# A change to a kernel

A Trainium2 kernel in Tile. Each change is traced through the code before it is run; then its result is given, and at the end why.

## The inputs

From the reference program:

~~~python
D_MODEL = 1024
BATCH = 1
SEQ = 1024
DEPTH = 1
GRID_W = 64
CTX_LEN = 256
EPS = 1e-6
DA_HEADS = 4
DA_D = 64
DA_DV = 2 * DA_D
ROPE_AXIS_DIM = DA_D // 2
ROPE_THETA = 10000.0
Q_BLOCK = 128
GDN_HEADS = 4
GDN_DK = 128
GDN_DV = 128
CONV_K = 3
CHUNK = 64
N_EXPERTS = 16
EXPERT_FF = 1024
CAP_FACTOR = 2
DA_QK = DA_HEADS * 2 * DA_D
DA_V = DA_HEADS * DA_DV
GDN_QK = GDN_HEADS * GDN_DK
GDN_V = GDN_HEADS * GDN_DV
GDN_QKV = 2 * GDN_QK + GDN_V
GDN_AB = 2 * 2 * GDN_HEADS
D_MIX = DA_V + GDN_V
IN_SPLIT_POINTS = (DA_QK, 2 * DA_QK, 2 * DA_QK + DA_V, 2 * DA_QK + DA_V + GDN_QKV, 2 * DA_QK + DA_V + GDN_QKV + GDN_V)
IN_COLS = 2 * DA_QK + DA_V + GDN_QKV + GDN_V + GDN_AB
SSM_WIDTH = D_MODEL // 2
SSM_GROUP = 16
SSM_GROUPS = SSM_WIDTH // SSM_GROUP
SSM_STATE = 64
N_HEADS = 8
HEAD_DIM = 64
ATTN_WIDTH = N_HEADS * HEAD_DIM
KV_DIM = HEAD_DIM
IDX_HEADS = 4
IDX_DIM = 64
INDEX_TOPK = 256
N_BRANCH = 2
D_FF = -(-8 * D_MODEL // (3 * 256)) * 256
RMS_EPS = 1e-6
DT_MIN = 1e-3
def setup_inputs(seed=0):
    out = dict(first_inputs(seed))
    for name, value in second_inputs(seed + 1).items():
        if name != "x":
            out[name + "_2"] = value
    return out
def setup_inputs(seed=0):
    import zlib
    import numpy as np
    out = dict(_drawn_inputs(seed))
    spreads = {}
    factors = {'b_mod': 3.756,
     'norm1_g': 3.579,
     'gdn_norm_g': 4.614,
     'lam_q1': 6.201,
     'lam_k1': 2.882,
     'lam_q2': 8.0,
     'lam_k2': 5.76,
     'da_subln_g': 4.333,
     'norm2_g': 4.183,
     'norm1_g_2': 5.786,
     'A_re_2': 64.0,
     'A_im_2': 33.184,
     'log_dt_2': 35.656,
     'B_re_2': 47.48,
     'B_im_2': 47.736,
     'C_re_2': 45.928,
     'C_im_2': 47.12,
     'b_glu_2': 48.995,
     'q_norm_g_2': 8.0,
     'k_norm_g_2': 8.0,
     'idx_k_norm_g_2': 8.0,
     'norm2_g_2': 3.576}
    for name, (base, spread) in spreads.items():
        noise = np.random.default_rng([zlib.crc32(name.encode()), seed]).standard_normal(out[name].shape)
        drawn = base * np.exp(spread * noise) if base else spread * noise
        out[name] = jnp.asarray(drawn.astype(out[name].dtype))
    for name, factor in factors.items():
        out[name] = (out[name] * factor).astype(out[name].dtype)
    return out
~~~

## The kernel

This version passes the check below. Parts that the changes do not touch are left out, as marked.

~~~python
import math
from contextlib import ExitStack
import numpy as np
import concourse.bass as bass
import concourse.tile as tile
from concourse import mybir
from concourse.masks import make_identity
F32 = mybir.dt.float32
F32R = mybir.dt.float32r
BF = mybir.dt.bfloat16
I32 = mybir.dt.int32
U32 = mybir.dt.uint32
# ... lines 13 to 15 left out
PSUM = bass.MemoryType.PSUM
DRAM = bass.MemoryType.DRAM
D = 1024
L = 1024
# ... lines 20 to 24 left out
class Ctx:
    def __init__(self, tc, I, out):
        self.tc, self.nc, self.I, self.out = tc, tc.nc, I, out
        self.pjb = None
        self.sub = self.nc.vector.tensor_sub
    def pool(self, es, name, bufs=1, space=None, side=None):
# ... lines 31 to 36 left out
    def mm(self, out, lhsT, rhs, start, stop):
        self.nc.tensor.matmul(out, lhsT, rhs, start=start, stop=stop, skip_group_check=True)
    def mm3(self, out, a, b, start, stop):
        self.mm(out, a[0], b[0], start, False)
        self.mm(out, a[0], b[1], False, False)
        self.mm(out, a[1], b[0], False, stop)
    def split(self, h, l, src):
        self.nc.scalar.activation(h, src, AF.Copy)
        self.nc.vector.tensor_sub(l, src, h.bitcast(F32))
    def wunit(self, src, kt, n):
        nc = self.nc
        raw = self.wraw.tile([128, kt, n], F32, name="wraw")
        nc.sync.dma_start(raw, src)
        h = self.wh.tile([128, kt, n], F32R, name="wh")
        l = self.wh.tile([128, kt, n], F32R, name="wl")
        nc.scalar.activation(h, raw, AF.Copy)
        self.sub(l, raw, h.bitcast(F32))
        return h, l
    def wblock(self, w, c0, n, per=4):
# ... lines 56 to 64 left out
    def rstd(self, pool, out, ss, n, width, scale, eps=EPS):
        t = pool.tile([128, n], F32, name="rstd_t")
        self.nc.vector.tensor_scalar(t, ss, scale, eps, op0=ALU.mult, op1=ALU.add)
        self.nc.gpsimd.tensor_tensor(out, t, self.mhalf[:, 0:1].to_broadcast([128, n]), op=ALU.pow)
def setup(K, cst):
    nc, I = K.nc, K.I
    K.ident = cst.tile([128, 128], F32, name="ident")
    make_identity(nc, K.ident)
    K.mhalf = cst.tile([128, 1], F32, name="mhalf")
    nc.vector.memset(K.mhalf, -0.5)
    K.ones = cst.tile([128, 128], F32, name="ones")
    nc.vector.memset(K.ones, 1.0)
    K.epsc = cst.tile([128, 1], F32, name="epsc")
    nc.vector.memset(K.epsc, EPS)
    K.iotap = cst.tile([128, 1], F32, name="iotap")
    nc.gpsimd.iota(K.iotap, pattern=[[0, 1]], base=0, channel_multiplier=1, allow_small_or_imprecise_dtypes=True)
    K.iota1 = cst.tile([128, 128], F32, name="iota1")
    nc.gpsimd.iota(K.iota1, pattern=[[1, 128]], base=1, channel_multiplier=0, allow_small_or_imprecise_dtypes=True)
    st = cst.tile([128, 128], F32, name="vecstage")
    nc.gpsimd.memset(st, 0.0)
    K.col = {}
# ... lines 86 to 90 left out
        K.col[name] = (r, n)
# ... lines 92 to 95 left out
        K.col[name] = (r, 8)
        r += 8
    K.nrows = r
# ... lines 99 to 101 left out
        K.col[name] = (r, 1)
        r += 1
    assert r <= 128
    K.vst = st
    K.vec = cst.tile([128, 128], F32, name="vec")
def vcol(K, name, i=0, n=1):
    r, _ = K.col[name]
    return K.vec[:, r + i:r + i + n]
def mod_set(K, s, ps, modsb, tag):
    nc = K.nc
    q = ps.tile([128, 512], F32, name="modps", tag=tag)
    for k in range(8):
        for h in range(2):
# ... lines 115 to 118 left out
            for i in range(2):
                j = 2 * h + i
                K.mm(q[32 * j:32 * j + 32, :], K.sct[:, k, :], w[:, i * 512:(i + 1) * 512], k == 0, k == 7)
    nc.scalar.activation(modsb, q, AF.Copy)
def stage_norm1(K, cst, hp):
    nc, I, tc = K.nc, K.I, K.tc
    K.hh = hp.tile([128, 8, NT], F32R, name="hh")
    K.hl = hp.tile([128, 8, NT], F32R, name="hl")
    with ExitStack() as s:
        wk = K.pool(s, "n1w", 2)
# ... lines 129 to 133 left out
        K.sct = cst.tile([128, 8, 32], F32, name="sct")
# ... lines 135 to 143 left out
        S = cst.tile([128, 2, 8], F32, name="modS")
        B = cst.tile([128, 2, 8], F32, name="modB")
        mv = mt.rearrange("p b (j r) -> p j b r", r=32)
        for c in range(2):
            nc.vector.tensor_add(md[:, c, :].rearrange("p (j b) -> p j b", b=4), mv[:, :, :, c],
                                 vcol(K, "b_mod", 0, 16).rearrange("p (j b) -> p j b", b=4))
            nc.vector.scalar_tensor_tensor(S[:, c, :], md[:, c, 8:16], 1.0, vcol(K, "norm1_g", 0, 8),
                                           op0=ALU.add, op1=ALU.mult)
            nc.vector.tensor_copy(B[:, c, :], md[:, c, 0:8])
        for c0, n in CHUNKS:
            xs = []
            for t in range(c0 // 128, (c0 + n) // 128):
# ... lines 156 to 164 left out
                xs.append(x)
            cc = 1 if c0 == 0 else 0
            for k in range(8):
# ... lines 168 to 171 left out
                nc.scalar.activation(ht[:, :n], tp[:, :n], AF.Identity, bias=B[:, cc, k:k + 1], scale=S[:, cc, k:k + 1])
# ... lines 173 to 181 left out
def proj_N(K, ps, w, t, n):
    q = ps.tile([128, 512], F32, name="pj", bufs=K.pjb)
    s = slice(t * 128, (t + 1) * 128)
# ... lines 185 to 187 left out
def bc4(ap):
    return ap.unsqueeze(2).to_broadcast([128, 4, 128])
def gdn_scalars(K, gs, wk, ps, w):
    nc, I = K.nc, K.I
# ... lines 192 to 204 left out
    nc.scalar.activation(e, e, AF.Exp, scale=-1.0)
# ... lines 206 to 210 left out
    K.g = g
    tp = K.ga.tile([128, 512], F32, name="ga")
# ... lines 213 to 215 left out
    K.tri = []
    for d in range(2):
# ... lines 218 to 222 left out
        K.tri.append(m)
    cp = K.ga.tile([128, 512], F32, name="ga")
    G = cp[:, 0:80].rearrange("p (t c) -> p t c", c=8)
    for d in range(2):
        K.mm(cp[:, 40 * d:40 * d + 40], K.tri[d], g[:, :, 4 * d:4 * d + 4], True, True)
    K.mm(cp[:, 80:160], K.ones, g[:, :, 0:8], True, True)
    G = gs.tile([128, 2, 10, 4], F32, name="G")
    GL = gs.tile([128, 2, 10, 4], F32, name="GL")
    nc.vector.tensor_copy(G, cp[:, 0:80].rearrange("p (d t c) -> p d t c", d=2, c=4))
    nc.vector.tensor_copy(GL, cp[:, 80:160].rearrange("p (t d c) -> p d t c", d=2, c=4))
    K.nG = gs.tile([128, 2, 10, 4], F32, name="nG")
    nc.vector.tensor_scalar(K.nG, G, -1.0, None, op0=ALU.mult)
    K.nGb = gs.tile([128, 2, 10, 4], F32, name="nGb")
    for d in range(2):
        nc.vector.tensor_add(K.nGb[:, d], K.nG[:, d], g[:, :, 8 + 4 * d:12 + 4 * d])
    K.rq = gs.tile([128, 8, 4], F32, name="rq")
    K.identr = gs.tile([128, 128], F32R, name="identr")
    nc.vector.tensor_copy(K.identr, K.ident)
    K.mask = []
    for d in range(2):
# ... lines 243 to 245 left out
        K.mask.append(m.rearrange("p h i -> p (h i)"))
    kds = gs.tile([128, 2, 10, 4], F32, name="kds")
    nc.vector.tensor_sub(kds, GL, G)
    nc.scalar.activation(kds, kds, AF.Exp)
    nc.scalar.activation(G, G, AF.Exp)
# ... lines 251 to 254 left out
    K.eG, K.glb, K.kds, K.beta = G, GL, kds, beta
def gdn_conv(K, wk, ps, w, blk, dst):
    nc = K.nc
    for h in range(4):
# ... lines 259 to 263 left out
        for c0, n in (LAT if blk == 0 else CHUNKS):
            q = proj_T(K, ps, w, h * 128, 128, c0, n)
            o = c0 + (1 if c0 < LC else 2)
            nc.scalar.activation(raw[:, o:o + n], q[:, :n], AF.Copy)
# ... lines 268 to 273 left out
        nc.scalar.activation(o, raw[:, s + 1:s + 1 + N], AF.Copy, scale=cw[1])
# ... lines 275 to 289 left out
def gdn_prep(K, wk, t):
    nc = K.nc
    s = slice(t * 128, (t + 1) * 128)
    lat = t >= 2
    kr = wk.tile([128, 4, 128], F32, name="kr", bufs=2)
    vt = wk.tile([128, 4, 128], F32, name="vt")
    nc.sync.dma_start(kr, K.kTd[:, :, s])
    nc.sync.dma_start(vt, K.vTd[:, :, s])
    tp = K.ga.tile([128, 4, 128], F32, name="ga")
    for h in range(4):
        nc.tensor.transpose(tp[:, h], kr[:, h], K.ident)
# ... lines 301 to 303 left out
    kn = wk.tile([128, 4, 128], F32, name="kn", bufs=2)
    nc.vector.tensor_mul(kn, tp, bc4(rk))
    nc.sync.dma_start(K.ktk[t], kn)
    tp = K.ga.tile([128, 4, 128], F32, name="ga")
    for h in range(4):
        nc.tensor.transpose(tp[:, h], kn[:, h], K.ident)
    kt = wk.tile([128, 4, 128], F32, name="kt", bufs=2)
    nc.scalar.activation(kt, tp, AF.Copy)
    tp = K.ga.tile([128, 4, 128], F32, name="ga")
    for h in range(4):
        nc.tensor.transpose(tp[:, h], vt[:, h], K.ident)
    vn = wk.tile([128, 4, 128], F32, name="vn")
    nc.scalar.activation(vn, tp, AF.Copy)
    nc.sync.dma_start(K.vtk[t], vn)
    kk = K.ga.tile([128, 4, 128], F32, name="ga")
    for h in range(4):
        K.mm(kk[:, h], kt[:, h], kt[:, h], True, True)
    kks = wk.tile([128, 4, 128], F32, name="kks", bufs=2)
    nc.scalar.activation(kks, kk, AF.Copy)
    if lat:
        qt = wk.tile([128, 4, 128], F32, name="qt", bufs=2)
        nc.sync.dma_start(qt, K.qTd[:, :, (t - 2) * 128:(t - 1) * 128])
        tp = K.ga.tile([128, 4, 128], F32, name="ga")
# ... lines 327 to 330 left out
        qk = K.ga.tile([128, 4, 128], F32, name="ga")
        for h in range(4):
            K.mm(qk[:, h], kt[:, h], qt[:, h], True, True)
        qks = wk.tile([128, 4, 128], F32, name="qks", bufs=2)
        nc.scalar.activation(qks, qk, AF.Copy)
    for d in range(2):
        gr = K.ga.tile([128, 4, 128], F32, name="ga")
        for h in range(4):
            K.mm(gr[:, h], K.g[:, t, 4 * d + h:4 * d + h + 1].to_broadcast([128, 128]), K.tri[d], h == 0, True)
        if lat:
            eg = wk.tile([128, 4, 128], F32, name="eg", bufs=2)
            nc.scalar.activation(eg, gr, AF.Exp)
            nc.gpsimd.tensor_mul(eg, eg, qt)
            nc.sync.dma_start(K.Qd[d, t - 2], eg)
        K.mm(gr.rearrange("p h i -> p (h i)"), K.identr, K.mask[d], False, True)
        e1 = wk.tile([128, 4, 128], F32, name="e1", bufs=2)
        if lat:
            for h in range(4):
                nc.scalar.activation(e1[:, h], gr[:, h], AF.Exp, bias=K.nG[:, d, t, h:h + 1])
            nc.vector.tensor_mul(e1, e1, qks)
            nc.sync.dma_start(K.Qk[d, t - 2], e1)
            e1 = wk.tile([128, 4, 128], F32, name="e1", bufs=2)
        for h in range(4):
            nc.scalar.activation(e1[:, h], gr[:, h], AF.Exp, bias=K.nGb[:, d, t, h:h + 1])
        nc.vector.tensor_mul(e1, e1, kks)
        nc.sync.dma_start(K.Ad[d, t].rearrange("h j i -> j h i"), e1)
def gdn_invert(K, wk, t0s, nt):
    nc = K.nc
    nu = nt * 4
    a = wk.tile([128, 32, 32], F32, name="ia")
    if nu < 16:
        nc.gpsimd.memset(a, 0.0)
    for d in range(2):
        for b in range(4):
            p0 = d * 64 + b * 16
            for i in range(nt):
                t = t0s[d] + i
                nc.sync.dma_start(a[p0 + i * 4:p0 + i * 4 + 4], K.Ad[d, t, :, b * 32:(b + 1) * 32, b * 32:(b + 1) * 32])
    m = wk.tile([128, 32, 32], F32, name="im")
    nc.vector.tensor_scalar(m[0:64], a[0:64], -1.0, None, op0=ALU.mult)
    nc.vector.tensor_scalar(m[64:128], a[64:128].rearrange("p j i -> p i j"), -1.0, None, op0=ALU.mult)
    x = wk.tile([128, 32, 32], F32, name="ix")
    nc.gpsimd.memset(x, 0.0)
    nc.gpsimd.memset(x.rearrange("p j i -> p (j i)")[:, 0:1024:33], 1.0)
    tmp = a
    for j in range(31, 0, -1):
        w = 32 - j
        nc.vector.tensor_mul(tmp[:, 0:j, 0:w], m[:, 0:j, j:j + 1].to_broadcast([128, j, w]),
                             x[:, j:j + 1, j:32].to_broadcast([128, j, w]))
        nc.vector.tensor_add(x[:, 0:j, j:32], x[:, 0:j, j:32], tmp[:, 0:j, 0:w])
    xt = m
    nc.vector.tensor_copy(xt, x.rearrange("p j i -> p i j"))
    for d in range(2):
        for b in range(4):
            p0 = d * 64 + b * 16
            for i in range(nt):
                t = t0s[d] + i
                sl = (d, t, slice(0, 4), slice(b * 32, (b + 1) * 32), slice(b * 32, (b + 1) * 32))
# ... lines 389 to 436 stand in the diff
    nc = K.nc
    lat = t >= 2
    last = (t == 9) if d == 0 else (t == 2)
    X = wk.tile([128, 4, 128], F32, name="sX", bufs=2)
    k = wk.tile([128, 4, 128], F32, name="sk", bufs=2)
    v = wk.tile([128, 4, 128], F32, name="sv", bufs=2)
    nc.sync.dma_start(X, K.Xm[d, t])
    nc.sync.dma_start(v, K.vtk[t])
    nc.sync.dma_start(k, K.ktk[t])
    if lat:
        qd = wk.tile([128, 4, 128], F32, name="sqd", bufs=2)
        aq = wk.tile([128, 4, 128], F32, name="saq", bufs=2)
        nc.sync.dma_start(qd, K.Qd[d, t - 2])
        nc.sync.dma_start(aq, K.Qk[d, t - 2])
    S = K.S[d]
    pu = K.ga.tile([128, 4, 128], F32, name="ga")
    if S is not None:
        wt = wk.tile([128, 4, 128], F32, name="swt", bufs=2)
        nc.sync.dma_start(wt, K.Wm[d, t])
    for h in range(4):
        K.mm(pu[:, h], X[:, h], v[:, h], h == 0, S is None)
    if S is not None:
        for h in range(4):
            K.mm(pu[:, h], wt[:, h], S[:, h], False, True)
    u = wk.tile([128, 4, 128], F32, name="u", bufs=2)
    nc.vector.tensor_mul(u, pu, bc4(K.beta[:, d, t, :]))
    if not last:
        kd = wk.tile([128, 4, 128], F32, name="kd")
        nc.gpsimd.tensor_mul(kd, k, bc4(K.kds[:, d, t, :]))
        pS = K.ga.tile([128, 4, 128], F32, name="ga")
        for h in range(4):
            K.mm(pS[:, h], kd[:, h], u[:, h], True, True)
        S2 = wk.tile([128, 4, 128], F32, name=f"S{d}")
        if S is None:
            nc.scalar.activation(S2, pS, AF.Copy)
        else:
            tS = wk.tile([128, 4, 128], F32, name="tS")
            nc.gpsimd.tensor_mul(tS, S, bc4(K.glb[:, d, t, :]))
            nc.vector.tensor_add(S2, tS, pS)
        K.S[d] = S2
    if lat:
        po = K.ga.tile([128, 4, 128], F32, name="ga")
        for h in range(4):
            K.mm(po[:, h], qd[:, h], S[:, h], h == 0, False)
        for h in range(4):
            K.mm(po[:, h], aq[:, h], u[:, h], False, True)
        if first:
            o = wk.tile([128, 4, 128], F32, name="ogs")
            nc.scalar.activation(o, po, AF.Copy)
# ... lines 486 to 488 left out
def gdn_out(K, wk, t, po):
# ... lines 490 to 501 left out
    nc.gpsimd.tensor_mul(sg, sg, bc4(q[:, 2]))
    nc.vector.tensor_mul(sg, sg, o)
    tp = K.ga.tile([128, 4, 128], F32, name="ga")
# ... lines 505 to 507 left out
    nc.scalar.activation(y, tp, AF.Copy)
    nc.sync.dma_start(K.yTd[:, 4:8, t * 128:(t + 1) * 128], y)
SHUF = [(i + 16) % 32 for i in range(32)]
def da_proj_qk(K, wk, ps, w, h, dst, ctx):
    nc = K.nc
    b = 0 if ctx else LC
    for c0, n in (CHUNKS if ctx else LAT):
        q = proj_T(K, ps, w, h * 128, 128, c0, n)
        r = wk.tile([128, 512], F32, name="ra")
        nc.scalar.activation(r[:, :n], q[:, :n], AF.Copy)
# ... lines 518 to 525 left out
def da_lambda(K, wk, ps):
    nc, I = K.nc, K.I
# ... lines 528 to 533 left out
    nc.vector.reduce_sum(s, pr, axis=AX.X)
# ... lines 535 to 539 left out
    K.mm(p[:, 0:1], K.ones[0:1, :], r, True, True)
    nc.vector.tensor_copy(K.nlam, p[:, 0:1])
def da_load(K, hd, wk, h):
# ... lines 543 to 549 left out
    lo, hi = slice(0, 64), slice(64, 128)
    Q, KS = [], []
    kl = hd.tile([128, NT], F32R, name="da_kl")
    for i, (a, b) in enumerate(((lo, hi), (hi, lo))):
        qs = hd.tile([128, L], F32R, name=f"da_qs{i}")
        nc.scalar.activation(qs[a], q[a], AF.Copy, scale=-0.125)
        nc.vector.scalar_tensor_tensor(qs[b], q[a], -0.125, qs[a].bitcast(F32), op0=ALU.mult, op1=ALU.subtract)
        ks = hd.tile([128, NT], F32R, name=f"da_ks{i}")
        nc.scalar.activation(ks[a], k[a], AF.Copy)
        nc.scalar.activation(ks[b], k[a], AF.Copy)
        nc.vector.tensor_sub(kl[a], k[a], ks[a].bitcast(F32))
        Q.append(qs)
        KS.append(ks)
    return Q, KS, kl, v
def da_unit(K, wk, ps, hd, qb, o):
    nc = K.nc
    Q, KS, kl, v = hd
    qs = slice(qb * 128, (qb + 1) * 128)
# ... lines 568 to 572 left out
    for i in range(2):
        half = slice(0, 64) if i == 0 else slice(64, 128)
        e = wk.tile([128, NT], F32, name=f"E{i}")
        for j, (c0, n) in enumerate(cs):
            p = ps.tile([128, 512], F32, name="sc", bufs=3)
            K.mm(p[:, :n], Q[i][:, qs], KS[i][:, c0:c0 + n], True, False)
            K.mm(p[:, :n], Q[i][half, qs], kl[half, c0:c0 + n], False, True)
            nc.vector.tensor_reduce(mn[:, i, j:j + 1], p[:, :n], axis=AX.X, op=ALU.min)
            nc.scalar.activation(e[:, c0:c0 + n], p[:, :n], AF.Exp, bias=mn[:, i, j:j + 1], scale=-1.0,
                                 accum_out=ls[:, i, j:j + 1])
        E.append(e)
    nc.vector.tensor_reduce(t[:, 0], mn, axis=AX.X, op=ALU.min)
    for i in range(2):
        nc.scalar.activation(sc[:, i], mn[:, i], AF.Exp, scale=-1.0, bias=t[:, 0, i:i + 1])
    nc.vector.tensor_mul(l2, ls, sc)
    nc.vector.reduce_sum(t[:, 1], l2, axis=AX.X)
# ... lines 589 to 595 left out
    at = wk.tile([128, 10, 128], F32, name="at")
    for k0 in range(0, 10, 4):
# ... lines 598 to 601 left out
        nc.scalar.activation(at[:, k0:k0 + n], tp[:, :n], AF.Copy)
    po = ps.tile([128, 128], F32, name="po", bufs=1)
    for k in range(10):
        K.mm(po, at[:, k], v[:, k], k == 0, k == 9)
# ... lines 606 to 620 left out
    return K.wblock(w, c0, 512, per=2)
# ... lines 622 to 631 left out
def v_proj(K, wk, ps, w):
    nc = K.nc
    for t in range(10):
        q = proj_N(K, ps, w, t, 512)
        o = wk.tile([128, 512], F32, name="ra")
        nc.scalar.activation(o, q, AF.Copy)
        nc.sync.dma_start(K.vd[t * 128:(t + 1) * 128, :], o)
def stage_mixer(K, cst, dr, rows):
    nc, I, tc = K.nc, K.I, K.tc
    K.kTd = dr.tile([128, 4, NT], F32, name="kTd")
    K.vTd = dr.tile([128, 4, NT], F32, name="vTd")
    K.qTd = dr.tile([128, 4, L], F32, name="qTd")
    K.ktk = dr.tile([10, 128, 4, 128], F32, name="ktk")
    K.vtk = dr.tile([10, 128, 4, 128], F32, name="vtk")
    K.Ad = dr.tile([2, 10, 4, 128, 128], F32, name="Ad")
    K.Xd = dr.tile([2, 10, 4, 128, 128], F32, name="Xd")
    K.Td = dr.tile([2, 10, 4, 128, 128], F32, name="Td")
    K.Xm = dr.tile([2, 10, 128, 4, 128], F32, name="Xm")
    K.Wm = dr.tile([2, 10, 128, 4, 128], F32, name="Wm")
    K.Qd = dr.tile([2, 8, 128, 4, 128], F32, name="Qd")
    K.Qk = dr.tile([2, 8, 128, 4, 128], F32, name="Qk")
    K.qrd = dr.tile([4, 128, L], F32, name="qrd")
    K.krd = dr.tile([4, 128, NT], F32, name="krd")
    K.vd = dr.tile([NT, 512], F32, name="vd")
    K.sgd = dr.tile([8, 128, 4, 128], F32, name="sgd")
    K.ogd = dr.tile([8, 128, 4, 128], F32, name="ogd")
    K.yTd = dr.tile([128, 8, L], F32, name="yTd")
    K.nlam = cst.tile([128, 1], F32, name="nlam")
    K.dagr = cst.tile([128, 128], F32, name="dagr")
    nc.sync.dma_start(K.dagr, I["da_subln_g"].to_broadcast([128, 128]))
    nc.vector.tensor_scalar(K.dagr, K.dagr, 0.8, None, op0=ALU.mult)
    with ExitStack() as s0:
        gs = K.pool(s0, "gs", 1)
        sp = s0.enter_context(ExitStack())
        K.ga = K.pool(sp, "gap", GAB, PSUM)
        sr = s0.enter_context(ExitStack())
        with ExitStack() as s1:
            K.wraw = K.pool(s1, "wraw", 2)
            K.wh = K.pool(s1, "wh", 5)
            hp = K.pool(s1, "hp", 1)
            stage_norm1(K, cst, hp)
            ps = K.pool(s1, "pjp", 8 - GAB, PSUM)
            win = I["w_in"][0]
            with ExitStack() as s2:
                wk = K.pool(s2, "cvw", 2)
                da_lambda(K, wk, ps)
                gdn_scalars(K, gs, wk, ps, K.wblock(win, 3584, 16))
                gdn_conv(K, wk, ps, wcols(K, win, 2048), 1, K.kTd)
                s5_prep(K, cst, dr, K.pool(s2, "s5w", 1), K.ga)
                gdn_conv(K, wk, ps, wcols(K, win, 1536), 0, K.qTd)
                gdn_conv(K, wk, ps, wcols(K, win, 2560), 2, K.vTd)
                zt = wk.tile([128, 512], F32, name="zt", bufs=1)
                nc.gpsimd.memset(zt, 0.0)
                for dst in (K.Xd, K.Td):
                    for d in range(2):
                        nc.sync.dma_start(
                            dst[d].rearrange("t h j i -> (t h j i)").rearrange("(a p f) -> p a f", p=128, f=512),
                            zt.unsqueeze(1).to_broadcast([128, 10, 512]))
            wk = K.pool(sr, "gw", 1, side="right")
            for ts in ((0, 1), (2, 3, 4, 5), (6, 7, 8, 9)):
                for t in ts:
# ... lines 693 to 704 stand in the diff
            nc.sync.dma_start(K.cos, I["rope_cos"])
            nc.sync.dma_start(K.sin, I["rope_sin"])
            w = wcols(K, win, 0)
            for h in range(4):
                da_proj_qk(K, wk, ps, w, h, K.qrd, False)
            w = wcols(K, win, 512)
            for h in range(4):
                da_proj_qk(K, wk, ps, w, h, K.krd, True)
            v_proj(K, wk, ps, wcols(K, win, 1024))
            gate_proj(K, wk, ps, wcols(K, win, 3072))
        with ExitStack() as s1:
            wk = K.pool(s1, "sw", 1)
            K.S = [None, None]
            o0 = list(range(10))
            o1 = [1, 0] + list(range(9, 1, -1))
            seen = set()
            for s in range(10):
                for d, t in ((0, o0[s]), (1, o1[s])):
                    gdn_step(K, wk, t, d, t not in seen)
                    seen.add(t)
            sr.close()
            rp = K.pool(rows, "rows", 1, side="right")
            ap = K.pool(s0, "macc", 2, side="right")
            ps = K.pool(s1, "dap", 1, PSUM)
            hdp = K.pool(s1, "hd", 1)
            wk = K.pool(s1, "daw", 2)
            for h in range(4):
                hd = da_load(K, hdp, wk, h)
                for g in range(2):
                    o = wk.tile([128, 4, 128], F32, name="o_sb")
                    for j in range(4):
                        da_unit(K, wk, ps, hd, 4 * g + j, o[:, j])
                    da_out(K, wk, ps, h, g, o)
            mod_rows(K, rp, ap, K.ga)
def mod_rows(K, rp, ap, ps):
    nc, I = K.nc, K.I
    acc = ap.tile([128, 4096], F32, name="macc", bufs=1)
    for k in range(8):
        for h in range(2):
            w = ap.tile([128, 2048], F32, name="mw")
            c0 = 2048 * (h + 1)
            nc.sync.dma_start(w, I["w_mod"][0, k * 128:(k + 1) * 128, c0:c0 + 2048])
# ... lines 747 to 753 left out
    for i in range(4):
        r = rp.tile([128, 1024], F32, name=f"modrow{i}")
        for c in range(2):
            q = ps.tile([128, 512], F32, name="ga")
            K.mm(q, K.ones, acc[:, i * 1024 + c * 512:i * 1024 + (c + 1) * 512], True, True)
# ... lines 759 to 761 left out
        rows.append(r)
    K.gt1, K.sh2, K.g2, K.gt2 = rows
    for c in range(2):
        s = slice(c * 512, (c + 1) * 512)
# ... lines 766 to 768 left out
def stage_wout(K, bp, dr):
    nc, I = K.nc, K.I
    K.xacc = dr.tile([L, D], F32, name="xacc")
    K.h2d = dr.tile([L, D], F32, name="h2d")
    K.affT = bp.tile([16, L], F32, name="affT")
    K.aux = bp.tile([128, 8, 16, 5], BF, name="aux")
    with ExitStack() as s:
        ps = K.pool(s, "wop", 2, PSUM)
        wk = K.pool(s, "wow", 2)
# ... lines 778 to 780 left out
        for t in range(8):
            ts = slice(t * 128, (t + 1) * 128)
# ... lines 783 to 785 left out
            nc.scalar.activation(yh, y, AF.Copy)
# ... lines 787 to 791 left out
            for c in range(2):
                cs = slice(c * 512, (c + 1) * 512)
# ... lines 794 to 806 left out
            for k0 in (0, 4):
# ... lines 808 to 810 left out
                nc.scalar.activation(hT[:, k0:k0 + 4], tp, AF.Copy)
            lg = ps.tile([128, 512], F32, name="lg")
            for k in range(8):
                K.mm(lg[:16, 0:128], wr[:, k, :], hT[:, k], k == 0, k == 7)
            lt = wk.tile([16, 128], F32, name="lt")
            nc.scalar.activation(lt, lg[:16, 0:128], AF.Copy)
# ... lines 817 to 819 left out
            nc.vector.reduce_max(sm[:, 0:1], lp[:, 0:16], axis=AX.X)
# ... lines 821 to 846 left out
    one = wk.tile([16, L], F32, name="one16", tag="hid")
    nc.gpsimd.memset(one, 1.0)
    nc.vector.tensor_tensor_scan(wa, one, sel, 0.0, op0=ALU.mult, op1=ALU.add)
    nc.vector.tensor_mul(wa, wa, sel)
    K.slot = bp.tile([128, 8, 16], F32, name="slot")
# ... lines 852 to 856 left out
def stage_moe(K, bp):
    nc, I = K.nc, K.I
    with ExitStack() as s:
        K.wraw = K.pool(s, "mraw", 6)
        K.wh = K.pool(s, "mwh", 4)
        wk = K.pool(s, "mow", 2)
# ... lines 863 to 866 left out
        def pick(e):
# ... lines 868 to 871 left out
            for t in range(8):
                K.mm(p[:, 0:5], oh[:, t], K.aux[:, t, e, :], t == 0, t == 7)
# ... lines 874 to 878 left out
            g = wk.tile([128, 1], F32, name="eg", bufs=4)
# ... lines 880 to 887 left out
        def matmul(w, e, xh, xl, tag):
            q = [ps.tile([128, 512], F32, name=tag, bufs=2) for _ in range(2)]
            for k0 in range(0, 8, 2):
                h, l = unit(w, e, k0)
                for c in range(2):
                    cs = slice(c * 512, (c + 1) * 512)
# ... lines 894 to 907 left out
        for e in range(16):
# ... lines 909 to 911 left out
            pg = matmul(I["w_gate"], e, xh, xl, "pg")
            hid = wk.tile([128, D], F32, name="hid")
            for c in range(2):
                nc.scalar.activation(hid[:, c * 512:(c + 1) * 512], pg[c], AF.Silu)
            pu = matmul(I["w_up"], e, xh, xl, "pu")
            for c in range(2):
                cs = slice(c * 512, (c + 1) * 512)
                nc.vector.tensor_mul(hid[:, cs], hid[:, cs], pu[c])
            hh, hl = transposed(hid, "h")
            py = matmul(I["w_down"], e, hh, hl, "pg")
            ye = wk.tile([128, D], F32, name="ye", bufs=1)
            for c in range(2):
                cs = slice(c * 512, (c + 1) * 512)
                nc.vector.scalar_tensor_tensor(ye[:, cs], py[c], gate[e], K.gt2[:, cs], op0=ALU.mult, op1=ALU.mult)
# ... lines 926 to 928 left out
def s5_prep(K, cst, dr, wk, ps):
    nc, I = K.nc, K.I
    V, P = nc.vector, nc.gpsimd
    K.s5i = dr.tile([32, 128, 128], F32, name="s5i")
    K.s5o = dr.tile([32, 128, 128], F32, name="s5o")
    K.s5p = dr.tile([32, 64, 256], F32, name="s5p")
    K.s5k = dr.tile([32, 16, 240], F32, name="s5k")
    K.rho = cst.tile([128, 32], F32, name="rho")
    def T(name, n=1):
        return wk.tile([128, 32], F32, name="s5" + name) if n == 1 else wk.tile([128, n, 32], F32, name="s5" + name)
# ... lines 939 to 942 left out
    ldt = T("dt")
    nc.sync.dma_start(ldt, I["log_dt_2"].to_broadcast([128, 32]))
    t1 = T("t1")
# ... lines 946 to 950 left out
    def expm1(name, z, one):
        k, r, o, p2 = T("ek"), T("er"), T(name), wk.tile([128, 32], I32, name="s5ei")
# ... lines 953 to 963 left out
    A = T("A", 2)
    tp = ps.tile([128, 4, 128], F32, name="ga")
# ... lines 966 to 969 left out
    z, x = T("z"), T("x")
    V.tensor_mul(z, ar, dt)
    V.tensor_mul(x, ai, dt)
    den = T("den")
# ... lines 974 to 977 left out
    n = T("n")
# ... lines 979 to 982 left out
    y, y2, s, cm = T("y"), T("y2"), T("s"), T("cm")
# ... lines 984 to 994 left out
    pr, pi = T("pr", 9), T("pi", 9)
    V.memset(pr[:, 0], 1.0)
    V.memset(pi[:, 0], 0.0)
    mag, co = T("mag"), T("co")
# ... lines 999 to 1002 left out
    u, v = T("u", 4), T("v", 4)
    for k in (1, 2, 4):
        a, b, o = slice(1, 1 + k), slice(k, k + 1), slice(k + 1, 2 * k + 1)
        B = [q[:, b].to_broadcast([128, k, 32]) for q in (pr, pi)]
        V.tensor_mul(u[:, :k], pr[:, a], B[0])
        P.tensor_mul(v[:, :k], pi[:, a], B[1])
        V.tensor_sub(pr[:, o], u[:, :k], v[:, :k])
        u, v = T("u", 4), T("v", 4)
        V.tensor_mul(u[:, :k], pr[:, a], B[1])
        P.tensor_mul(v[:, :k], pi[:, a], B[0])
        V.tensor_add(pi[:, o], u[:, :k], v[:, :k])
        u, v = T("u", 4), T("v", 4)
# ... lines 1015 to 1017 left out
    nr, cr, ci = T("nr"), T("cr"), T("ci")
# ... lines 1019 to 1041 left out
    for nm, m in (("b", 16), ("a", 8)):
        tc_, ts_ = T("c" + nm, m), T("s" + nm, m)
# ... lines 1044 to 1046 left out
        while k < m:
            V.tensor_scalar(co, cm, 1.0, None, op0=ALU.add)
            C = co.unsqueeze(1).to_broadcast([128, k, 32])
            S = s.unsqueeze(1).to_broadcast([128, k, 32])
# ... lines 1051 to 1053 left out
            P.tensor_mul(v[:, :k], ts_[:, :k], S)
# ... lines 1055 to 1058 left out
            P.tensor_mul(v[:, :k], tc_[:, :k], S)
# ... lines 1060 to 1063 left out
        tabs.append((tc_, ts_))
    (cb, sb), (ca, sa) = tabs
    lo, hi = slice(0, 64), slice(64, 128)
# ... lines 1067 to 1071 left out
    V.tensor_scalar(bv[lo, 1], bv[lo, 1], -1.0, None, op0=ALU.mult)
# ... lines 1073 to 1091 left out
    for i in range(2):
        tp = ps.tile([128, 4, 128], F32, name="ga")
        for a in range(4):
            nc.tensor.transpose(tp[:, a], cs[:, a, i], K.ident)
        nc.scalar.activation(cv[:, i].rearrange("p g q -> p (g q)"), tp.rearrange("p a x -> p (a x)"), AF.Copy)
    V.tensor_scalar(cv[hi, 0], cv[hi, 0], -1.0, None, op0=ALU.mult)
# ... lines 1098 to 1107 left out
    G = 4
    for q0 in range(0, 32, G):
        gs = slice(q0, q0 + G)
        def outer(E, name, n, m, a, b, c, d, op, h=128):
            sh = [h, G, n, m]
# ... lines 1113 to 1117 left out
        def ga(t, n0, n, h=128):
            return t[:h, n0:n0 + n, gs].rearrange("p t g -> p g t")
        e3, e2 = (lambda t: t.unsqueeze(3)), (lambda t: t.unsqueeze(2))
        f = outer(V, "s5f", 8, 16, e3(ga(pr, 0, 8)), e2(bb[:, gs]), e3(ga(pi, 0, 8)), e2(jb[:, gs]), ALU.add)
        co_ = outer(V, "s5c", 9, 16, e3(ga(pr, 0, 9)), e2(cv[:, 0, gs]), e3(ga(pi, 0, 9)), e2(cv[:, 1, gs]), ALU.subtract)
        A_, B_ = [ga(t, 0, 8, 64) for t in (ca, sa)], [ga(t, 0, 16, 64) for t in (cb, sb)]
# ... lines 1124 to 1128 left out
        wi = wk.tile([128, G, 128], F32, name="s5wi")
        tp = ps.tile([128, 4, 128], F32, name="ga")
        for g in range(G):
            nc.tensor.transpose(tp[:, g], f[:, g].rearrange("p t q -> p (t q)"), K.ident)
        nc.scalar.activation(wi, tp, AF.Copy)
        nc.sync.dma_start(K.s5i[gs].rearrange("g p x -> p g x"), wi)
        nc.sync.dma_start(K.s5o[gs].rearrange("g p x -> p g x"), co_[:, :, 1:9].rearrange("p g t q -> p g (t q)"))
        kp = ps.tile([128, 4, 128], F32, name="ga")
        for g in range(G):
            K.mm(kp[32 * g:32 * g + 32, 0], bb[:, q0 + g:q0 + g + 2].rearrange("p g q -> p (g q)"),
                 co_[:, g, 0:8].rearrange("p t q -> p (t q)"), True, True)
        ks = wk.tile([128, 128], F32, name="s5ks")
        nc.scalar.activation(ks, kp[:, 0], AF.Copy)
        V.scalar_tensor_tensor(ks[:, 0:16], dl, dc[:, q0 // 4:q0 // 4 + 1], ks[:, 0:16], op0=ALU.mult, op1=ALU.add)
        for g in range(G):
            nc.sync.dma_start(K.s5k[q0 + g, :, 112:240], ks[32 * g:32 * g + 16])
def s5_main(K, wk, ps, uTd, yd):
# ... lines 1146 to 1150 left out
    lo, hi = slice(0, 64), slice(64, 128)
    T = [128, 4, 128]
    for h in range(2):
        y = wk.tile([128, 16, 128], F32, name="s5y")
        for b in range(4):
            g0 = 16 * h + 4 * b
            gs = slice(g0, g0 + 4)
            wi, wo, u, m = (wk.tile(T, F32, name="s5" + n) for n in ("wi", "wo", "u", "m"))
# ... lines 1159 to 1163 left out
            for p in (lo, hi):
# ... lines 1165 to 1167 left out
            e = ps.tile(T, F32, name="s5e")
            yp = ps.tile(T, F32, name="s5yp")
            for g in range(4):
                K.mm(e[:, g], wi[:, g], u[:, g], g == 0, True)
            for g in range(4):
                K.mm(yp[:, g], m[:, g], u[:, g], g == 0, False)
            a, r, z, c = (wk.tile(T, F32, name="s5" + n) for n in "arzc")
            V.tensor_mul(a, e, co)
            V.tensor_mul(r[lo], e[hi], si[hi])
            V.scalar_tensor_tensor(r[hi], e[lo], -1.0, si[lo], op0=ALU.mult, op1=ALU.mult)
# ... lines 1178 to 1182 left out
            V.scalar_tensor_tensor(r[lo], z[hi], -1.0, si[hi], op0=ALU.mult, op1=ALU.mult)
            V.tensor_mul(r[hi], z[lo], si[lo])
# ... lines 1185 to 1187 left out
            for g in range(4):
                K.mm(yp[:, g], wo[:, g], s[:, g, 0:128], False, True)
# ... lines 1190 to 1194 left out
def stage_norm2(K, hp, dr):
    nc, I = K.nc, K.I
    K.hh = hp.tile([128, 8, L], F32R, name="hh")
    K.hl = hp.tile([128, 8, L], F32R, name="hl")
    K.x1d = dr.tile([L, D], F32, name="x1d")
    with ExitStack() as s:
        wk = K.pool(s, "n2w", 2)
# ... lines 1202 to 1205 left out
        for c0 in (0, 512):
            xs = []
            for t in range(c0 // 128, c0 // 128 + 4):
# ... lines 1209 to 1220 left out
                xs.append(x)
            for k in range(8):
# ... lines 1223 to 1227 left out
                nc.scalar.activation(o, tp, AF.Copy, scale=g)
# ... lines 1229 to 1232 left out
LO, HI = slice(0, 64), slice(64, 128)
def stack(K, dst, src):
    for par, (a, b) in enumerate(((LO, HI), (HI, LO))):
        K.nc.scalar.activation(dst[a, par], src[a], AF.Copy)
        K.nc.vector.tensor_sub(dst[b, par], src[a], dst[a, par].bitcast(F32))
def idx_tile(K, wk, ps, w, t):
    nc = K.nc
    ts = slice(t * 128, (t + 1) * 128)
    q = proj_N(K, ps, w, t, 452)
    raw = wk.tile([128, 452], F32, name="xr")
    nc.scalar.activation(raw, q[:, 0:452], AF.Copy)
    nc.scalar.activation(K.V[:, t, 0:64], raw[:, 64:128], AF.Copy)
# ... lines 1245 to 1260 left out
    for i, (nm, H, Lw) in enumerate((("k_norm_g_2", K.kh, K.kl), ("idx_k_norm_g_2", K.ih, K.il))):
        g = vcol(K, nm)
        nc.scalar.activation(H[:, ts], tp[:, i], AF.Copy, scale=g)
# ... lines 1264 to 1269 left out
    acc = K.X[t]
# ... lines 1271 to 1282 left out
def scores(K, lg, q, half, kh, kl, n):
    n2 = 0 if n <= 512 else max(256, n - 512)
    o = 512 - (n - n2) if n2 else 0
    for c0, m in ((0, n - n2), (n - n2, n2)):
        if m:
            c, k = slice(o + c0, o + c0 + m), slice(c0, c0 + m)
            K.mm(lg[:, c], q, kh[:, k], True, False)
            K.mm(lg[:, c], q[half], kl[half, k], False, True)
    return lg[:, o:o + n]
def q_tile(K, wk, ps, w, t):
# ... lines 1293 to 1297 left out
    nc.vector.reduce_sum(ss[:, 0], sq, axis=AX.X)
# ... lines 1299 to 1304 left out
    nc.scalar.activation(qt, tp, AF.Copy, scale=vcol(K, "q_norm_g_2"))
    nc.sync.dma_start(K.qsd[t], qt)
class Chain:
    def __init__(self, K, wk, b, by_sign):
        self.K, self.wk, self.b, self.by_sign = K, wk, b, by_sign
        self.n, self.x = (b + 1) * 128, K.X[b]
# ... lines 1311 to 1313 left out
        return self.wk.tile([128, 1], dt, name="b" + name + ("a" if self.by_sign else "v"))
# ... lines 1315 to 1317 left out
    def step(self, k):
        V = self.K.nc.vector
        cnt, cand = self.t("n"), self.cand.bitcast(F32)
        if self.by_sign:
            jk = self.wk.tile([128, 1024], BF, name="bja", bufs=1)
            self.K.nc.scalar.activation(jk[:, :self.n], self.x, AF.Sign, bias=cand, scale=-1.0, accum_out=cnt)
# ... lines 1324 to 1344 left out
    def finish(self):
        V = self.K.nc.vector
        if self.by_sign:
# ... lines 1348 to 1350 left out
            u, lo, hi = self.t("u", U32), self.t("l", U32), self.t("h", U32)
            V.tensor_tensor(u, self.cand, self.neg, op=ALU.bitwise_xor)
            V.tensor_scalar(lo, u, 0xFFFF, None, op0=ALU.bitwise_and)
            V.tensor_scalar(hi, u, 16, None, op0=ALU.logical_shift_right)
            lf, hf, cy = self.t("lf"), self.t("hf"), self.t("cy")
            V.tensor_add(lf, lo, up)
            V.tensor_scalar(cy, lf, 65536.0, None, op0=ALU.is_ge)
            V.tensor_add(hf, hi, cy)
            V.scalar_tensor_tensor(lf, cy, -65536.0, lf, op0=ALU.mult, op1=ALU.add)
            lo, hi = self.t("l", U32), self.t("h", U32)
            V.tensor_copy(lo, lf)
            V.tensor_copy(hi, hf)
            V.tensor_scalar(hi, hi, 16, None, op0=ALU.logical_shift_left)
            u, c = self.t("u", U32), self.t("c", U32)
            V.tensor_tensor(u, hi, lo, op=ALU.bitwise_or)
            V.tensor_tensor(c, u, self.neg, op=ALU.bitwise_xor)
            self.cand = c
        T = self.cand.bitcast(F32)
        gt, need = self.t("g"), self.t("w")
        self.count_gt(T, gt)
        V.tensor_scalar(need, gt, -1.0, 256.0, op0=ALU.mult, op1=ALU.add)
        return T, need
# ... lines 1373 to 1378 left out
def select(K, wk, blocks):
# ... lines 1380 to 1384 left out
    for ch in chains:
        T, need = ch.finish()
        n, x = ch.n, ch.x
        e = wk.tile([128, 1024], BF, name="se", bufs=1)
        V.tensor_scalar(e[:, :n], x, T, None, op0=ALU.is_equal)
# ... lines 1390 to 1392 left out
        V.scalar_tensor_tensor(e[:, :n], x, T, e[:, :n], op0=ALU.is_gt, op1=ALU.add)
        V.tensor_scalar(K.M[ch.b], e[:, :n], -NEG, NEG, op0=ALU.mult, op1=ALU.add)
def attend(K, wk, ps, b):
# ... lines 1396 to 1401 left out
    for hp in range(2):
        po = ps.tile([128, 2, 2, 128], F32, name="po", bufs=1)
        for pp in range(2):
            p = 2 * hp + pp
            st = wk.tile([128, 8], F32, name="ast")
            S = []
            for par in range(2):
# ... lines 1409 to 1411 left out
                nc.vector.tensor_tensor_reduce(out=s[:, :n], in0=lg, in1=K.M[b], scale=1.0, scalar=MASKED,
                                               op0=ALU.add, op1=ALU.max, accum_out=st[:, par:par + 1])
                nc.vector.tensor_scalar(st[:, 2 + par:3 + par], st[:, par:par + 1], -0.125, None, op0=ALU.mult)
                nc.scalar.activation(s[:, :n], s[:, :n], AF.Exp, scale=0.125, bias=st[:, 2 + par:3 + par],
# ... lines 1416 to 1418 left out
                S.append(s)
            for k0 in range(0, b + 1, 2):
                kn = min(2, b + 1 - k0)
                tp = ps.tile([128, 2, 2, 128], F32, name="tp")
                for k in range(kn):
                    for par in range(2):
                        nc.tensor.transpose(tp[:, k, par], S[par][:, (k0 + k) * 128:(k0 + k + 1) * 128], K.ident)
                h = wk.tile([128, 2, 2, 128], F32R, name="aph", bufs=3)
                l = wk.tile([128, 2, 2, 128], F32R, name="apl", bufs=3)
                K.split(h[:, :kn], l[:, :kn], tp[:, :kn])
                for k in range(kn):
                    kt = k0 + k
                    K.mm(po[:, pp], K.V[:, kt], h[:, k], kt == 0 and pp == 0, False)
                    K.mm(po[LO, pp], K.V[:, kt, 0:64], l[:, k], False, kt == b)
        lw = wk.tile([64, 2, 2, 128], F32, name="aol")
        nc.scalar.activation(lw, po[HI], AF.Copy)
# ... lines 1435 to 1438 left out
def u_tile(K, wk, ps, f):
# ... lines 1440 to 1442 left out
    for c in range(2):
        q = proj_T(K, ps, w, 0, 128, c * 512, 512)
        nc.scalar.activation(o[:, :, c * 64:c * 64 + 64], q.rearrange("p (c t) -> p t c", t=8), AF.Copy)
    nc.sync.dma_start(K.uTd[f * 128:(f + 1) * 128], o)
def gate_tile(K, wk, ps, f):
# ... lines 1448 to 1450 left out
    for c in range(2):
        q = proj_T(K, ps, w, 0, 128, c * 512, 512)
        nc.scalar.activation(o[:, c * 512:(c + 1) * 512], q, AF.Copy)
    nc.sync.dma_start(K.sgt[f], o)
def stage_attn(K, dr):
    nc = K.nc
    K.qsd = dr.tile([8, 128, 4, 128], F32, name="qsd")
    K.uTd = dr.tile([512, 8, 128], F32, name="uTd")
    K.sgt = dr.tile([16, 128, L], F32, name="sgt")
    K.yatd = dr.tile([128, 4, L], F32, name="yatd")
    with ExitStack() as s:
        hp = K.pool(s, "h2p", 1)
        kp = K.pool(s, "kvp", 1)
        K.kh = kp.tile([128, L], F32R, name="kh")
        K.kl = kp.tile([128, L], F32R, name="kl")
        K.V = kp.tile([128, 8, 128], F32R, name="V")
        mk = kp.tile([128, 36 * 128], BF, name="madd")
        x = kp.tile([128, 33 * 128], F32, name="isc")
        K.ones_row = kp.tile([128, L], BF, name="onesr")
        nc.gpsimd.memset(K.ones_row, 1.0)
        o = lambda b: b * (b + 1) // 2 * 128
        K.M = [mk[:, o(b):o(b + 1)] for b in range(8)]
        K.X = [None, None] + [x[:, o(b) - 384:o(b + 1) - 384] for b in range(2, 8)]
# ... lines 1474 to 1489 left out
        K.wraw = K.pool(s, "w3r", 2)
        K.wh = K.pool(s, "w3h", 2)
        ps = K.pool(s, "b3p", 2, PSUM)
        K.pjb = 1
        fk = K.pool(s, "fil", 2)
        wk = K.pool(s, "atw", 2)
# ... lines 1496 to 1508 left out
    K.pjb = None
# ... lines 1510 to 1513 left out
def branch(K, wk, ps, w, y, gate, first, put):
    nc = K.nc
    for f0 in range(0, 8, 2):
        hs, ls = K.wblock(w, f0 * 128, 256)
        for f in range(f0, f0 + 2):
# ... lines 1519 to 1525 left out
            for c in range(2):
                cs, m = slice(c * 512, (c + 1) * 512), slice((f - f0) * 128, (f - f0 + 1) * 128)
# ... lines 1528 to 1536 left out
def glu(K, wk, ps, yd, yh, yl):
    nc, I = K.nc, K.I
    wh, wl = K.wblock(I["w_glu_2"][0], 0, 512, per=2)
    src = yd.rearrange("(k p) t c -> p k (t c)", p=128)
    for c in range(2):
        cs = slice(c * 512, (c + 1) * 512)
# ... lines 1543 to 1548 left out
        for f in range(4):
            q = ps.tile([128, 512], F32, name="pj", bufs=2)
            m = slice(f * 128, (f + 1) * 128)
# ... lines 1552 to 1558 left out
            nc.scalar.activation(oh, sv, AF.Copy)
            nc.vector.tensor_sub(ol, sv, oh.bitcast(F32))
def stage_merge(K, big, dr):
    nc, I = K.nc, K.I
    yd = dr.tile([512, 8, 128], F32, name="ysd")
    mad = dr.tile([8, 128, L], F32, name="mad")
    with ExitStack() as s:
        K.wraw = K.pool(s, "w4r", 2)
        K.wh = K.pool(s, "w4h", 4)
        wk = K.pool(s, "mgw", 2)
# ... lines 1569 to 1580 left out
        A = big.tile([128, 8, L], F32R, name="A")
        B = big.tile([128, 8, L], F32R, name="B")
        branch(K, wk, ps, I["w_proj_ssm_2"][0], (yh, yl), 0, mad, (A, B))
    return A, B
def stage_out2(K, A, B, dr):
    nc, I = K.nc, K.I
    K.x2d = dr.tile([L, D], F32, name="x2d")
    with ExitStack() as s:
        K.wraw = K.pool(s, "w5r", 2)
        K.wh = K.pool(s, "w5h", 8)
        wk = K.pool(s, "o2w", 2)
# ... lines 1592 to 1595 left out
        for t in range(8):
            ts = slice(t * 128, (t + 1) * 128)
# ... lines 1598 to 1600 left out
            for c in range(2):
                cs = slice(c * 512, (c + 1) * 512)
                q = ps.tile([128, 512], F32, name="pj", bufs=4)
                for k in range(8):
                    K.mm3(q, (A[:, k, ts], B[:, k, ts]), (w[c][0][k], w[c][1][k]), k == 0, k == 7)
# ... lines 1606 to 1611 left out
            for k0 in (0, 4):
# ... lines 1613 to 1615 left out
                K.split(A[:, k0:k0 + 4, ts], B[:, k0:k0 + 4, ts], tp)
FF = 22
def stage_ffn(K, big, A, B, out):
    nc, I = K.nc, K.I
    with ExitStack() as s:
        hp = K.pool(s, "hidp", 1)
        K.wraw = K.pool(s, "w6r", 2)
        K.wh = K.pool(s, "w6h", 3)
        wk = K.pool(s, "ffw", 2)
# ... lines 1625 to 1627 left out
        for f in range(FF):
            g, u = (K.wblock(w, f * 128, 128, per=8) for w in (wg, wu))
            for c in range(2):
                cs = slice(c * 512, (c + 1) * 512)
                P = []
                for wh, wl in (g, u):
                    q = ps.tile([128, 512], F32, name="pj")
                    for k in range(8):
                        K.mm3(q, (wh[k], wl[k]), (A[:, k, cs], B[:, k, cs]), k == 0, k == 7)
                    P.append(q)
# ... lines 1638 to 1641 left out
        l = big.tile([128, 8, L], F32R, name="B")
        wdv = wd.rearrange("(k p) n -> p k n", p=128)
        for c in range(2):
            cs = slice(c * 512, (c + 1) * 512)
            Q = [ps.tile([128, 512], F32, name="pj") for _ in range(8)]
            for k in range(FF):
# ... lines 1648 to 1651 left out
                for t in range(8):
                    ts = slice(t * 128, (t + 1) * 128)
                    K.mm3(Q[t], (h[:, i, ts], l[:, i, ts]), (wh[:, k % 2], wl[:, k % 2]), k == 0, k == FF - 1)
            for t in range(8):
                ts = slice(t * 128, (t + 1) * 128)
# ... lines 1657 to 1661 left out
def block2_tail(K, dr, out):
    with ExitStack() as s:
        big = K.pool(s, "big", 1)
        A, B = stage_merge(K, big, dr)
        stage_out2(K, A, B, dr)
        stage_ffn(K, big, A, B, out)
def run_all(tc, I, out):
    K = Ctx(tc, I, out)
# ... lines 1670 to 1700 left out
def kernel(**inputs):
# ... lines 1702 to 1714 left out
    for i, (shape, dtype) in enumerate(_OUTS):
        dt = _mybir.dt.from_np(_np.dtype(dtype))
        outs.append(nc.dram_tensor(f"out_{i}_dram", shape, dt, kind="ExternalOutput").ap())
# ... lines 1718 to 1721 left out
~~~

## The check

Each version is built for the chip and then run in the instruction-level simulator with its race detector on. The run must end, and the outputs must be finite and agree with the reference within bounds. A version can fail by a data race, a semaphore race, a deadlock, NaN or inf, wrong values, a read of memory that it has not written, or a refusal by the build. The simulator fills memory that was never written with NaN and refuses most reads of bytes that still belong to an earlier tile. Tile gives a tile its slot at its first write; tiles of one tag take their slots in the order in which the code first writes them, while other ready work may be reordered; a deadlock over slots is found when the kernel is built.

## Change 1, to the kernel above

~~~diff
--- before.py
+++ after.py
@@ -389,48 +389,58 @@
                 pp = slice(p0 + i * 4, p0 + i * 4 + 4)
                 nc.sync.dma_start(K.Xd[sl], (x if d == 0 else xt)[pp])
                 nc.sync.dma_start(K.Td[sl], (xt if d == 0 else x)[pp])
-def gdn_merge(K, wk, t, d):
+def gdn_merge(K, wk, t):
     nc = K.nc
     def new(name, tag, n=128, bufs=2):
         return wk.tile([128, 4, n], F32, name=name, tag=tag, bufs=bufs)
-    B, X, T = new("mB", "kr"), new("mX", "kn"), new("mT", "kt")
-    for o, s in ((B, K.Ad), (X, K.Xd), (T, K.Td)):
-        nc.sync.dma_start(o, s[d, t].rearrange("h j i -> j h i"))
+    def bank():
+        return K.ga.tile([128, 4, 128], F32, name="ga")
+    B, X, T = ([new(n + "0", a), new(n + "1", a)] for n, a in (("mB", "kr"), ("mX", "kn"), ("mT", "kt")))
+    for d in range(2):
+        for o, s in ((B, K.Ad), (X, K.Xd), (T, K.Td)):
+            nc.sync.dma_start(o[d], s[d, t].rearrange("h j i -> j h i"))
     G = new("mG", "kks", 64)
-    pg = K.ga.tile([128, 4, 128], F32, name="ga")
-    px = K.ga.tile([128, 4, 128], F32, name="ga")
+    pg, px = bank(), bank()
     pairs = []
-    for b in range(2):
-        lo, hi = slice(b * 64, b * 64 + 32), slice(b * 64 + 32, b * 64 + 64)
-        pairs.append((lo, hi) if d == 0 else (hi, lo))
-    for F, S in pairs:
+    for d in range(2):
+        for b in range(2):
+            lo, hi = slice(b * 64, b * 64 + 32), slice(b * 64 + 32, b * 64 + 64)
+            pairs.append((d, lo, hi) if d == 0 else (d, hi, lo))
+    for d, F, S in pairs:
         for h in range(4):
-            K.mm(pg[S, h, 0:32], B[F, h, S], T[F, h, F], True, True)
-        nc.scalar.activation(G[S, :, 0:32], pg[S, :, 0:32], AF.Copy, scale=-1.0)
-    for F, S in pairs:
+            K.mm(pg[S, h, 0:32], B[d][F, h, S], T[d][F, h, F], True, True)
+    nc.scalar.activation(G[:, :, 0:32], pg[:, :, 0:32], AF.Copy, scale=-1.0)
+    for d, F, S in pairs:
         for h in range(4):
-            K.mm(px[F, h, 0:32], G[S, h, 0:32], X[S, h, S], True, True)
-            K.mm(px[S, h, 0:32], X[S, h, S], G[S, h, 0:32], True, True)
-        nc.scalar.activation(X[F, :, S], px[F, :, 0:32], AF.Copy)
-        nc.vector.tensor_copy(T[S, :, F], px[S, :, 0:32])
+            K.mm(px[F, h, 0:32], G[S, h, 0:32], X[d][S, h, S], True, True)
+            K.mm(px[S, h, 32:64], X[d][S, h, S], G[S, h, 0:32], True, True)
+    for d, F, S in pairs:
+        nc.scalar.activation(X[d][F, :, S], px[F, :, 0:32], AF.Copy)
+        nc.vector.tensor_copy(T[d][S, :, F], px[S, :, 32:64])
+    pg, px = bank(), bank()
     lo, hi = slice(0, 64), slice(64, 128)
-    F, S = (lo, hi) if d == 0 else (hi, lo)
-    pg = K.ga.tile([128, 4, 128], F32, name="ga")
-    px = K.ga.tile([128, 4, 128], F32, name="ga")
-    for h in range(4):
-        K.mm(pg[S, h, 0:64], B[F, h, S], T[F, h, F], True, True)
-    nc.scalar.activation(G[S], pg[S, :, 0:64], AF.Copy, scale=-1.0)
-    for h in range(4):
-        K.mm(px[F, h, 0:64], G[S, h, :], X[S, h, S], True, True)
-    nc.vector.tensor_copy(X[F, :, S], px[F, :, 0:64])
-    nc.sync.dma_start(K.Xm[d, t], X)
-    if t != d:
-        k, bk, wt = new("mk", "vt", bufs=1), new("bk", "qks"), new("wt", "eg")
-        nc.sync.dma_start(k, K.ktk[t])
-        nc.vector.tensor_mul(bk, k, bc4(K.eG[:, d, t, :]))
-        pw = K.ga.tile([128, 4, 128], F32, name="ga")
+    pairs = [(0, lo, hi), (1, hi, lo)]
+    for d, F, S in pairs:
         for h in range(4):
-            K.mm(pw[:, h], bk[:, h], X[:, h], True, True)
+            K.mm(pg[S, h, 0:64], B[d][F, h, S], T[d][F, h, F], True, True)
+    G = new("mG2", "kks", 64)
+    nc.scalar.activation(G, pg[:, :, 0:64], AF.Copy, scale=-1.0)
+    for d, F, S in pairs:
+        for h in range(4):
+            K.mm(px[F, h, 0:64], G[S, h, :], X[d][S, h, S], True, True)
+    for d, F, S in pairs:
+        nc.vector.tensor_copy(X[d][F, :, S], px[F, :, 0:64])
+        nc.sync.dma_start(K.Xm[d, t], X[d])
+    k = new("mk", "vt", bufs=1)
+    nc.sync.dma_start(k, K.ktk[t])
+    for d in range(2):
+        if t == d:
+            continue
+        bk, wt = new("bk", "qks"), new("wt", "eg")
+        nc.gpsimd.tensor_mul(bk, k, bc4(K.eG[:, d, t, :]))
+        pw = bank()
+        for h in range(4):
+            K.mm(pw[:, h], bk[:, h], X[d][:, h], True, True)
         nc.scalar.activation(wt, pw, AF.Copy, scale=-1.0)
         nc.sync.dma_start(K.Wm[d, t], wt)
 def gdn_step(K, wk, t, d, first):
@@ -693,12 +703,10 @@
                     gdn_prep(K, wk, t)
                 if ts[0] == 6:
                     for t in range(6):
-                        for d in range(2):
-                            gdn_merge(K, wk, t, d)
+                        gdn_merge(K, wk, t)
                 gdn_invert(K, wk, (ts[0], ts[0]), len(ts))
-            for t in range(6, 10):
-                for d in range(2):
-                    gdn_merge(K, wk, (t, 15 - t)[d], d)
+            for t in (9, 8, 7, 6):
+                gdn_merge(K, wk, t)
             wk = K.pool(s1, "dpw", 2)
             K.cos = wk.tile([128, L], F32, name="cos", bufs=1)
             K.sin = wk.tile([128, L], F32, name="sin", bufs=1)
~~~

### Trace

1. Hunks.
- Hunk 1: `gdn_merge` loses `d` and handles both directions. `B`, `X`, `T` become two live tiles each in tags `kr`, `kn`, `kt` (`bufs=2`). `pairs` grows from 2 to 4 entries. One `pg` and one `px` bank of tag `ga` serve both directions. `G` is filled by one activation over 128 partitions. The second `px` matmul moves to columns `32:64`. The 64-level shares one `pg`, one `px` and a new tile `mG2` in tag `kks`. `k` is loaded once. `bk` moves to GpSimd.
- Hunk 2: the calls become `gdn_merge(K, wk, t)` for t in 0..5, then 9, 8, 7, 6.

2. The new `pairs` at the 32-level, as (d, F, S) in partitions:
- d=0, b=0: F=0:32, S=32:64
- d=0, b=1: F=64:96, S=96:128
- d=1, b=0: F=32:64, S=0:32
- d=1, b=1: F=96:128, S=64:96

The four S ranges are the four quadrants, each once, and so are the four F ranges.

3. Values in `pg`. `K.mm(pg[S, h, 0:32], B[d][F, h, S], T[d][F, h, F], True, True)` writes each quadrant from one pair only. `nc.scalar.activation(G[:, :, 0:32], pg[:, :, 0:32], ...)` reads 128 partitions, h 0..3, columns 0:32. The 16 matmuls write exactly that set, so no unwritten PSUM is read. Every matmul has `start=True`, which clears bits and leaves data alone. `G[S]` of d=0 sits on quadrants 1 and 3 and that of d=1 on quadrants 0 and 2, each read by the pair that produced it. The data flow holds.

4. Row tiles into `pg`. The row tile follows the start partition of `lhsT` and `rhs`, here F, and the column tile follows S. In issue order: row 0 to quadrant 1, row 64 to quadrant 3, row 32 to quadrant 0, row 96 to quadrant 2. Is any bank × quadrant written from two row tiles? No; each quadrant gets one. The old loop had two row tiles in this bank with an activation read traced between them, which ordered them. That read is now moved after all 16 matmuls, so four row tiles write one bank under queue order only. The Trainium skill, "PSUM — Partial Sum Buffer", quotes the vendor guide that different row tiles may not access one bank at once, while its measured collision between two TensorE writes is for one bank × quadrant. A detector working per bank would object here; one working per quadrant would not. This stays a possible fault.

5. Row tiles into `px` at the 32-level. Both matmuls of a pair take operands from S, so the row tile is S for both:
`K.mm(px[F, h, 0:32], G[S, h, 0:32], X[d][S, h, S], True, True)`
`K.mm(px[S, h, 32:64], X[d][S, h, S], G[S, h, 0:32], True, True)`
- Pair 1 (d=0): row 32 writes quadrant 0 columns 0:32 and quadrant 1 columns 32:64.
- Pair 2 (d=0): row 96 writes quadrant 2 columns 0:32 and quadrant 3 columns 32:64.
- Pair 3 (d=1): row 0 writes quadrant 1 columns 0:32 and quadrant 0 columns 32:64.
- Pair 4 (d=1): row 64 writes quadrant 3 columns 0:32 and quadrant 2 columns 32:64.

`px` is `[128, 4, 128]` fp32, 2048 bytes a partition, one bank. Quadrant 0 is written by row 32 and then row 0, quadrant 1 by the same two, and quadrants 2 and 3 by row 96 and then row 64. The bytes are disjoint, so the values would be right if the writes ran one after another.

6. What orders pair 1 against pair 3, or pair 2 against pair 4? In the old code each quadrant of `px` had a single row tile, and `nc.scalar.activation(X[F, :, S], px[F, :, 0:32], ...)` with the `tensor_copy` came between the pairs. Now both reads sit in a later loop. All 32 matmuls depend on the one activation that writes `G` and on the earlier DMA loads of `X`, so after the first wait nothing holds any of them. No pair reads what another pair writes. Tile gives two TensorE instructions on one bank queue order only, which does not suffice across row tiles. The Trainium skill, "TensorE: Matmul & The Clock Gate", states that matmuls start and end in program order but that matmuls on different row tiles run concurrently, a few nanoseconds apart. Program order therefore is not exclusion. The PSUM page reports a collision error for two row tiles writing one bank × quadrant at 4 or more fp32 columns; these write 32. Pair 2's eight matmuls lie between pairs 1 and 3, but they are no wait. This is an unordered PSUM bank conflict, first met at t=0 and repeated for every t.

7. Evacuation. ScalarE reads `px[F, :, 0:32]` and VectorE reads `px[S, :, 32:64]`; Tile serializes two engines on one bank of a tile. `X[d][F, :, S]` and `T[d][S, :, F]` keep the partitions and columns of the old version. All reads fall on written columns, by the table in step 5.

8. The 64-level. `pg`: row 0 (d=0) writes partitions 64:128 and row 64 (d=1) writes 0:64. `px`: row 64 writes 0:64 and row 0 writes 64:128. The quadrants are disjoint, so this is the weaker case of step 4 again. `mG2` reads `pg[:, :, 0:64]`, which the eight matmuls cover in full.

9. Slots. `kr`, `kn`, `kt` each hold two live tiles in two slots, and none needs a third before one is released; the earlier users from `gdn_prep` finish without depending on this merge. `mG` and `mG2` fill the two `kks` slots. `vt` has one slot, held by `k` through both `bk` products. In `ga`, `pg` is released once `G` is written. The value of `GAB` is in left-out lines. No cycle appears.

10. `nc.gpsimd.tensor_mul(bk, k, bc4(K.eG[:, d, t, :]))`: `bk`, `k` and `K.eG` are all SBUF, so GpSimd may take them. `k` is now loaded for t=0 and t=1 too, and is still read by the other direction. `if t == d: continue` skips (0,0) and (1,1), where `gdn_step` has `S is None`.

11. Hunk 2. The old tail ran d=0 for 6..9 and d=1 for 9..6; the new tail covers the same eight (t, d). `K.Xd` and `K.Td` for t 0..5 are written by the first two `gdn_invert` calls, and for 6..9 by the third, before the tail loop.

12. Weighing. Values, slots and operand legality check out in steps 3 and 7 to 11, so the build should succeed. The strongest fault is step 6: two row tiles write the same bank × quadrant of `px` with no semaphore, on every schedule. Steps 4 and 8 are possible earlier or later instances of the same class. The forecast is a data race reported as a PSUM bank conflict in the first `gdn_merge` call.

Verdict before the run: it fails with a data race (chance of passing: 17 in 100).

### Result

The version failed with a data race.

~~~text
PsumBankConflict: PSUM bank conflict (core 0): PE WRITE(ga_3842) and the earlier PE WRITE(ga_3842) both use PSUM bank 0, partitions 32-63, and nothing orders them: the earlier instruction is PE instruction #2073 and engine PE is only synchronized with PE instructions through #2062. PSUM collision: two Tensor Engine matmuls from different row tiles (stationary operands at SBUF partitions 32 and 0, tiling mode 32x32) write the same PSUM bank quadrant (partitions 32-63 and 32-63) without ordering. The PE array runs different row tiles of one tiling mode concurrently; on trn2 this is NRT error 1004 (PSUM_COLLISION) at 4 or more fp32 columns per matmul and silently wrong sums at 1-2 columns.
Prior Instruction I-3867 :  PE Matmult out=[dt.float32@ga_3842_set+16800:[[512, 32], [1, 32]]] in=[dt.float32@mG_3840_set+8384:[[256, 32], [1, 32]], dt.float32@mX0_3830_set+16800:[[512, 32], [1, 32]]] start_tensor_calc=True stop_tensor_calc=True tile_size=(32, 32) tile_position=(32, 32) 
Current Instruction I-3876 :  PE Matmult wait:S[DMAHW0_49]>=928 out=[dt.float32@ga_3842_set+16384:[[512, 32], [1, 32]]] in=[dt.float32@mX1_3831_set:[[512, 32], [1, 32]], dt.float32@mG_3840_set:[[256, 32], [1, 32]]] start_tensor_calc=True stop_tensor_calc=True tile_size=(32, 32) tile_position=(0, 32) 
~~~

## Trying a fix

Step 6 found this: I-3867 is pair 1's h=3 `px[S, h, 32:64]` write from row tile 32, and I-3876 is pair 3's h=0 `px[F, h, 0:32]` write from row tile 0, both on partitions 32-63 of `ga_3842`. Each product needs its own bank.

~~~diff
--- before.py
+++ after.py
@@ -401,5 +401,5 @@
             nc.sync.dma_start(o[d], s[d, t].rearrange("h j i -> j h i"))
     G = new("mG", "kks", 64)
-    pg, px = bank(), bank()
+    pg, px, py = bank(), bank(), bank()
     pairs = []
     for d in range(2):
@@ -414,8 +414,8 @@
         for h in range(4):
             K.mm(px[F, h, 0:32], G[S, h, 0:32], X[d][S, h, S], True, True)
-            K.mm(px[S, h, 32:64], X[d][S, h, S], G[S, h, 0:32], True, True)
+            K.mm(py[S, h, 32:64], X[d][S, h, S], G[S, h, 0:32], True, True)
     for d, F, S in pairs:
         nc.scalar.activation(X[d][F, :, S], px[F, :, 0:32], AF.Copy)
-        nc.vector.tensor_copy(T[d][S, :, F], px[S, :, 32:64])
+        nc.vector.tensor_copy(T[d][S, :, F], py[S, :, 32:64])
     pg, px = bank(), bank()
     lo, hi = slice(0, 64), slice(64, 128)
~~~

In `px` and in `py` every quadrant now receives one row tile, because the four F ranges and the four S ranges each cover the quadrants once. The 64-level writes were already disjoint. `py` adds a `ga` tile, but `pg` is free once `G` is written, before either product starts, so two slots would do. A hidden later fault remains the main risk; a quadrant-level detector already passed `pg`. Chance of passing: 86 in 100.

The patched version passed the check.

The run confirms that one row tile per quadrant in `px` and in `py` clears the conflict and that nothing later was hidden; it was not run on a chip. The patch cures the fault and gives up only one shared bank, for one more `ga` tile. "Each product needs its own bank" is too strong: one bank per direction would also give every quadrant a single row tile.

## Why change 1 failed

Two row tiles of one tiling mode may not write one bank × quadrant of PSUM without ordering, disjoint columns or not. The rule comes from the message and from the Trainium skill, "PSUM — Partial Sum Buffer". Before the change each direction had its own `px`, so each quadrant had one row tile. A chip would be harmed wherever the writes overlap: that page measured error 1004 at 4 or more fp32 columns, and these write 32.

The trace in hindsight. Steps 5 and 6 decided it. Step 6 is false in "after the first wait nothing holds any of them": the later matmul of the message carries `wait:S[DMAHW0_49]>=928`, a DMA wait that does not order it behind the earlier write. The doubts of steps 4 and 8, different row tiles on different quadrants of one bank, stand unchanged in the patched version, so the checker accepts them; that version was not run on a chip. Step 9 left the value of `GAB` open, as it stands in left-out lines. Step 10 is wrong that `k` is "now loaded for t=0 and t=1 too": the old code already loaded it at both, under `if t != d`, for the other direction; this had no bearing on the result. Step 6's "first met at t=0" is likely, since the message names no t.

To carry over. When matmuls of two loops are packed into one PSUM tile, list for each 32-partition output quadrant the start partitions of the operands that write it. Two different row tiles of one tiling mode on one bank × quadrant need a wait, an explicit drain or separate tiles, even at disjoint columns.
